# A change to a kernel

A Trainium2 kernel in raw Bass. Each change is traced through the code before it is run; then its result is given, and at the end why.

## The inputs

From the reference program:

~~~python
D_MODEL = 1024
BATCH = 1
SEQ = 256
DEPTH = 1
GRID_W = 64
CTX_LEN = 256
N_BRANCH = 3
D_BR = D_MODEL // 2
HY_ORDER = 2
HY_BANDS = 16
HY_POS_DIM = 1 + 2 * HY_BANDS
HY_FILTER_HID = 64
HY_DECAY_SLOW = 3.07
HY_DECAY_FAST = 15.35
FN_GROUPS = 4
FN_GROUP_W = D_BR // FN_GROUPS
ML_HEADS = 4
ML_HD = D_BR // ML_HEADS
ML_CHUNK = 128
ML_FGATE_LO = 3.0
ML_FGATE_HI = 6.0
P_HY = 3 * D_BR
P_FN = D_BR
P_ML = 4 * D_BR
P_MLG = 4 * ML_HEADS
P_GATE = N_BRANCH * D_MODEL
OFF_FN = P_HY
OFF_ML = OFF_FN + P_FN
OFF_MLG = OFF_ML + P_ML
OFF_GATE = OFF_MLG + P_MLG
P_TOT = OFF_GATE + P_GATE
MOE_GROUPS = 4
MOE_PER_GROUP = 4
MOE_EXPERTS = MOE_GROUPS * MOE_PER_GROUP
MOE_TOPK = 2
EXPERT_HID = D_MODEL // 4
EPS = 1e-6
DEPTH_2 = 2
HEAD_DIM = 64
D_MIX = D_MODEL
A_HEADS = (3 * D_MIX) // (8 * HEAD_DIM)
A_WIDTH = A_HEADS * HEAD_DIM
IDX_HEADS = 4
IDX_DIM = HEAD_DIM
DSA_TOPK_MAX = 256
B_HEADS = D_MIX // (4 * HEAD_DIM)
B_QK_DIM = HEAD_DIM // 2
B_WIDTH = B_HEADS * HEAD_DIM
def setup_inputs(seed=0):
    out = dict(first_inputs(seed))
    for name, value in second_inputs(seed + 1).items():
        if name != "x":
            out[name + "_2"] = value
    return out
def setup_inputs(seed=0):
    import zlib
    import numpy as np
    out = dict(_drawn_inputs(seed))
    spreads = {}
    factors = {'norm1_w': 3.059,
     'norm2_w': 5.322,
     'hy_f_freq': 3.845,
     'ml_conv_b': 8.0,
     'ml_norm_w': 5.69,
     'moe_rg_b': 8.0,
     'moe_re_b': 8.0,
     'diff_lambda_2': 3.7,
     'diff_subln_2': 8.0,
     'g_attn_2': 6.464,
     'g_ffn_2': 5.451,
     'g_final_2': 5.578}
    for name, (base, spread) in spreads.items():
        noise = np.random.default_rng([zlib.crc32(name.encode()), seed]).standard_normal(out[name].shape)
        drawn = base * np.exp(spread * noise) if base else spread * noise
        out[name] = __import__('jax').numpy.asarray(drawn.astype(out[name].dtype))
    for name, factor in factors.items():
        out[name] = (out[name] * factor).astype(out[name].dtype)
    return out
~~~

## The kernel

This version passes the check below. Parts that the changes do not touch are left out, as marked.

~~~python
import math
from contextlib import ExitStack
import concourse.bass as bass
import numpy as np
from concourse import mybir
F32 = mybir.dt.float32
I32 = mybir.dt.int32
ALU = mybir.AluOpType
ACT = mybir.ActivationFunctionType
AX = mybir.AxisListType
P = 128
T = 256
NT = T // P
D = 1024
KD = D // P
DBR = D // 2
# ... lines 17 to 27 left out
A_H, B_H, C_H, HD = 6, 4, 6, 64
# ... lines 29 to 37 left out
NS = 3
SLOT = 6144
CONST = {}
# ... lines 41 to 44 left out
    CONST[_n] = (_at, _w)
    _at += _w
NTABLE = _at
NCONST = NTABLE
# ... lines 49 to 66 left out
    for name, src, at, n in COLS:
# ... lines 68 to 91 left out
def shape_constants():
    blob = np.zeros((P, NTABLE), np.float32)
# ... lines 94 to 96 left out
    def rows(a):
# ... lines 98 to 134 left out
PASSES = ("q", "k", "kc", "v", "vc", "o", "vh", "x1", "x2", "fn")
# ... lines 136 to 141 left out
NROW = 2 * NA - 4
SUMMED_AT = 128
C_AT = {"c_ctx": 0, "c": 6, "c_2": 26}
MERGE_ORDER = (2, 1, 0)
QUAD = 4608
def unit_order():
# ... lines 148 to 155 left out
    rest = [("merge", j) for j in range(6)] + [("out1", j) for j in range(2)]
    return loads + rest, releases + rest
LOADS, RELEASES = unit_order()
STAGES = ([("moe1", 12 * G1, 1), ("in2_0", 6, 0), ("ada2", 1, 0), ("out2_0", 2, 0)]
          + NCH * [("ada2", 1, 0), ("ff", 1, 0)] + [("in2_1", 6, 0), ("out2_1", 2, 0), ("moe2", 35 * E2, 1)])
SUMS_BEFORE = {}
ADA_GROUP = {3: 0, 7: 1, NCH - 1: 2}
def half_done(sem, p, half):
    name = PASSES[p]
# ... lines 165 to 171 stand in the diff
def moe_steps(name):
    return [(j, c, w) for j in range(MOE_JOBS[name]) for c, w in enumerate(MOE_WIDTHS[name])]
def unit_plan():
    plan, n, wide = {}, 0, 0
    used, full, cfull = [0] * NCELL, [0] * NS, [0] * NCELL
    order = {unit: i + 1 for i, unit in enumerate(RELEASES)}
    at, quads = [0] * (NS * SLOT // 512), [0] * 4
    for name, j in LOADS:
        if name in ("merge", "out1"):
            s = wide % NS
            wide, full[s] = wide + 1, full[s] + 1
            span, count = range(12 * s, 12 * s + 12), full[s]
        else:
            s = min(range(4), key=lambda i: at[9 * i])
            quads[s] += 1
            span, count = range(9 * s, 9 * s + 9), quads[s]
        plan.setdefault(name, {})[j] = (s, max(at[i] for i in span), count)
        for i in span:
# ... lines 190 to 196 stand in the diff
        n += 1
        used[cell], cfull[cell] = n, cfull[cell] + 1
        return entry
    summed = {}
# ... lines 201 to 216 stand in the diff
        entries = []
        for j in range(count):
            s, j0 = wide % NS, len(plan.get(name, ((),))[0])
            entries.append((s, max(used[3 * s:3 * s + 3]), full[s] + 1))
            wide, full[s] = wide + 1, full[s] + 1
# ... lines 222 to 225 left out
            else:
                n += 1
                used[3 * s:3 * s + 3] = [n] * 3
        plan[name] = (plan.get(name, ((),))[0] + tuple(entries),)
    return plan
PLAN = unit_plan()
# ... lines 232 to 249 left out
R_AS, R_AR = 6144, 12288
R_MG, R_MA, R_MT, R_YA, R_HE, R_SE, R_ST, R_YE, R_IOTA, R_MW, R_YB, R_ROW = 0, 2048, 4096, 6144, 8192, 9728, 9920, 10944, 11968, 12096, 12288, 14400
# ... lines 252 to 255 left out
TURN_BANK = {"index": 4, "B": 4, "A0": 2, "A1": 7, "A2": 2, "C0": 2, "C1": 2, "C2": 2}
def turned_count(l, name):
    return len(TURNS) * l + list(TURNS).index(name) + 1
JOBS = [(br, h0, n, qb) for br, h0, n in (("B", 0, 4), ("B", 4, 4), ("A", 0, 4), ("A", 4, 2), ("C", 0, 4), ("C", 4, 2))
# ... lines 260 to 266 left out
TRS = ("x1", "ctx", "x2", "a0", "f0", "a1", "f1")
PAIRS, TILE = {4: (0, 2, 1, 3), 2: (0, 1)}, {4: 1, 2: 2}
LAM_INIT = [0.8 - 0.6 * math.exp(-0.3 * l) for l in range(2)]
def build(nc, A, blob_in, out):
    with ExitStack() as ctx:
        def sb(name, shape, dt=F32):
            return ctx.enter_context(nc.sbuf_tensor(name, shape, dt))
        sems = {}
        def sem(name):
            if name not in sems:
                sems[name] = ctx.enter_context(nc.semaphore(name))
            return sems[name]
        ring = sb("ring", [P, NS, SLOT])
        blob = sb("blob", [P, NCONST])
# ... lines 281 to 284 left out
        late = sb("late", [P, 2 * D])
        grow = sb("grow", [P, 2, D])
        arena = sb("arena", [P, ARENA])
        rowv = sb("rowv", [P, 2 * DBR])
# ... lines 289 to 312 left out
        dn = sb("dn", [P, 16])
# ... lines 314 to 338 left out
        h_flat = hT[:, :, :].rearrange("p k n -> p (k n)")
# ... lines 340 to 353 left out
        macc = late[:, :].rearrange("p (k n) -> p k n", k=KD)
        sgm = rowv[:, :].rearrange("p (i m n) -> p i m n", i=2, m=2)
        h3 = region(R_H3, NT, 2, 2, DBR)
        srow = region(R_SQ, 2 * DBR)
        xn2 = xn[:, :].rearrange("p (b n) -> p b n", b=NT)
        hTc = late[:, :].rearrange("p (k n) -> p k n", k=KD)
        all_ps = ps[:, :, :].rearrange("p b n -> p (b n)")
        full = [sem(f"slot{s}_full") for s in range(NS)]
# ... lines 362 to 372 stand in the diff
        one_head = [rowv[:, :].rearrange("p (h n) -> p h n", h=4), late[:, 0:D].rearrange("p (h n) -> p h n", h=4)]
        def pq(b, o, ri):
            at_ = R_PQ[b, o] + ri * DBR
            return arena[:, at_:at_ + DBR]
        def sq(b, o, ri):
            at_ = R_SQ + o * 2048 + b * 1024 + ri * DBR
            return arena[:, at_:at_ + DBR]
        rows_of = {name: nc.dram_tensor(f"rows_{name}", ((MOE_JOBS[name] - 1) * CAP, D), F32).ap() for name in MOE_JOBS}
# ... lines 381 to 387 stand in the diff
            def enter(entry):
                s, free, _ = entry
                if free:
                    sp.wait_ge(used, free)
                return s
            def columns(s, src, width, of=ring, ready=full):
                dst = of[:, s, 0:KD * width].rearrange("p (k n) -> p k n", k=KD)
                for a, b in ((0, 3), (3, 6), (6, 8)):
                    sp.dma_start(dst[:, a:b, :], src[a * P:b * P, :].rearrange("(k p) n -> p k n", p=P)).then_inc(ready[s], 16)
            def chunk(s, wg, wu, wd):
                for i, w in enumerate((wg, wu)):
                    sp.dma_start(ring[:, s, i * 2048:(i + 1) * 2048].rearrange("p (k n) -> p k n", k=KD),
                                 w.rearrange("(k p) n -> p k n", p=P)).then_inc(full[s], 16)
                sp.dma_start(ring[:, s, 4096:SLOT].rearrange("p (k n) -> p k n", k=2),
                             wd.rearrange("(k p) n -> p k n", p=P)).then_inc(full[s], 16)
            def straight(name, j):
                if (name, j) in SUMS_BEFORE:
                    sp.wait_ge(sem("ada_sum"), len(SUMMED) + SUMS_BEFORE[name, j])
# ... lines 406 to 426 left out
            def gate_and_branch(s, j):
                k, half = MERGE_ORDER[j // 2], j % 2
                src = A["w_in"][0, :, GATE0 + (2 * k + half) * 512:GATE0 + (2 * k + half + 1) * 512]
                dst = ring[:, s, 0:4096].rearrange("p (k n) -> p k n", k=KD)
                for a in (0, 4):
                    sp.dma_start(dst[:, a:a + 4, :],
                                 src[a * P:(a + 4) * P, :].rearrange("(k p) n -> p k n", p=P)).then_inc(full[s], 16)
                sp.dma_start(ring[:, s, 4096:SLOT].rearrange("p (k n) -> p k n", k=NBR),
                             A["w_branch"][0, k, :, half * 512:(half + 1) * 512].rearrange("(k p) n -> p k n", p=P)
# ... lines 436 to 438 left out
            done = {}
            g1, u1, d1 = A["moe_w_gate"][0], A["moe_w_up"][0], A["moe_w_down"][0]
            g2, u2, d2 = A["w_exp_gate_2"][0], A["w_exp_up_2"][0], A["w_exp_down_2"][0]
            def gate_up_cell(name, step, k):
# ... lines 443 to 451 stand in the diff
                    else:
                        sp.dma_start(dst, w2[job, rows, base:base + width]).then_inc(cell_full[cell], 16)
            def down_cell(name, step, m):
# ... lines 455 to 468 stand in the diff
                    if step < len(steps):
                        for k in range(KD):
                            gate_up_cell(name, step, k)
                    if step:
                        for m in range(steps[step - 1][2] // 256):
                            down_cell(name, step - 1, m)
            moe_cells("moe1")
            for name, n, _ in STAGES[1:-1]:
# ... lines 477 to 479 left out
            moe_cells("moe2")
            for b in range(NT):
                sp.wait_ge(sem("y_final"), b + 1)
                sp.dma_start(out[0, b * P:(b + 1) * P, :], xn2[:, b, :]).then_inc(sem("stored"), 16)
            sp.wait_ge(sem("stored"), 16 * NT)
# ... lines 485 to 491 stand in the diff
            pool.dma_start(rowv[:, :], A["b_in"][0, ML0 + 2 * DBR:MLG0].partition_broadcast(P)).then_inc(sem("rows_in"), 16)
            pool.dma_start(mlnw[:, :], A["ml_norm_w"][0].partition_broadcast(P)).then_inc(sem("rows_in"), 16)
            pool.dma_start(rb1[:, 0:4], A["moe_rg_b"][0].partition_broadcast(P)).then_inc(sem("rows_in"), 16)
            pool.dma_start(rb1[:, 4:20], A["moe_re_b"][0].partition_broadcast(P)).then_inc(sem("rows_in"), 16)
            pool.dma_start(rw[:, :, 0:4], A["moe_rg_w"][0].rearrange("(k p) n -> p k n", p=P)).then_inc(sem("rows_in"), 16)
            pool.dma_start(rw[:, :, 4:20], A["moe_re_w"][0].rearrange("(k p) n -> p k n", p=P)).then_inc(sem("rows_in"), 16)
            pool.dma_start(subln[:, :, :].rearrange("p a b -> p (a b)"),
                           A["diff_subln_2"].rearrange("a b -> (a b)").partition_broadcast(P)).then_inc(sem("rows_in"), 16)
            pool.dma_start(posi[:, :], A["positions_2"][0].rearrange("(b p) -> p b", p=P), allow_slow_non_contiguous=True).then_inc(sem("rows_in"), 16)
            pool.wait_ge(sem("hy_u"), 3)
            pool.dma_start(lamr[:, :, :, :].rearrange("p a b c -> p (a b c)"),
                           A["diff_lambda_2"].rearrange("a b c -> (a b c)").partition_broadcast(P)).then_inc(sem("rows_in"), 16)
            for name in ("moe1", "moe2"):
                for r0 in range(0, MOE_JOBS[name] * CAP, T):
# ... lines 506 to 513 stand in the diff
                pool.wait_ge(sem("flag"), i + 1)
                over = pool.value_load(flags[P - 1:P, i:i + 1], min_val=0, max_val=1)
                with pool.If(over > 0):
                    pool.drain()
                with pool.Else():
                    pool.wait_ge(sem(f"{name}_index"), 1)
                    pool.wait_ge(sem(f"{name}_sorted"), 16 * n_filled[name])
                    for t_ in range(picked[name]):
                        for b in range(NT):
                            pool.indirect_dma_start(sorted_of[name][:, :],
# ... lines 524 to 532 stand in the diff
                    for t_ in range(picked[name]):
                        for b in range(NT):
                            dst = region((R_YA, R_YB)[t_], NT, D)[:, b, :]
                            pool.indirect_dma_start(dst, None, rows_of[name][:, :],
# ... lines 537 to 540 left out
        def _(pe):
            mm = nc.tensor.matmul
            def busy(n, bank, at=0):
                for _ in range(n):
                    mm(ps[:, bank, at:at + T], const("ones"), blob[:, 0:T], start=True, stop=True)
            def unit(entry):
                s, _, n = entry
# ... lines 548 to 557 left out
            def ada_columns(g):
                pe.wait_ge(sem("strip_in"), STRIPS_1 + g + 1)
                rows = region(R_AR, 512)
# ... lines 561 to 570 left out
            def strip_rows(i):
# ... lines 572 to 574 left out
                s, _, n = PLAN[name][0][u]
# ... lines 576 to 578 left out
                at, rows = (0, 32) if i < 4 else (C_AT["c" if name == "ada0" else "c_2"] - (i - 4), NROW)
# ... lines 580 to 584 left out
                last.then_inc(sem("strip_mm") if i < 4 or i == LAST_STRIP else used, 1)
            def strip_columns(i):
                name, u = ADA_UNITS[i]
                s = PLAN[name][0][u][0]
                if i in SUMMED:
                    pe.wait_ge(sem("ada_sum"), SUMMED.index(i) + 1)
# ... lines 591 to 600 left out
                for m in range(4):
                    if i == LAST_STRIP:
                        dst = ps[:, 3, o + m:o + m + 4 * NROW - 3:4]
                    else:
                        dst = ps[:, 3, o + n * m:o + n * m + n]
                    last = mm(dst, quads[:, s, 4096 + m * P:4096 + (m + 1) * P], w, start=True, stop=True)
                last.then_inc(used, 1)
# ... lines 608 to 635 left out
            def turn(name, bank=4, fill=(0, 0), spare=0):
                i = TRS.index(name)
                for b in range(NT):
                    busy(fill[b], spare)
                    pe.wait_ge(sem("normed"), NT * i + b + 1)
# ... lines 641 to 645 left out
            def hT_part(name, k):
                if k % 2 == 0:
                    pe.wait_ge(sem("hT_low" if k < KD // 2 else "hT_high"), 2 * TRS.index(name) + 1 + (k % 4) // 2)
# ... lines 649 to 676 left out
            def done_sem(p, last):
                if PASSES[p] in ("k", "v"):
                    last.then_inc(sem("half_mm"), 1)
                else:
                    last.then_inc(used, 1)
            def piece(p, i):
                s, _, n = entries[IN1_UNIT[PASSES[p]]]
# ... lines 684 to 725 left out
            def gate_rows_in():
                pe.wait_ge(sem("rows_in"), 16 * N_ROWS_IN)
# ... lines 728 to 734 left out
            def gates_apart():
                pe.wait_ge(sem("ml_ready"), 2)
                pe.wait_ge(sem("rows_in"), 16 * N_ROWS_IN)
# ... lines 738 to 858 left out
            def branch_of(n):
# ... lines 860 to 870 left out
                if n % 2:
                    last.then_inc(used, 1)
# ... lines 873 to 949 left out
            def out_proj(name, src, ready=None):
                slots_ = [0, 0]
                for b in range(NT):
                    for half, entry in enumerate(PLAN[name][0]):
# ... lines 954 to 960 left out
                        if b:
                            last.then_inc(used, 1)
                    if b == 0:
                        last.then_inc(sem("first_rows_mm"), 1)
            def chunk_mm(s, n, first, last_, src=hT, cols=T, base=4, group=None):
# ... lines 966 to 988 left out
                m_.then_inc(used, 1)
            def moe_mm(name, i):
# ... lines 991 to 993 left out
                he, actT, actT8 = region(R_HE, 2, KD, CAP), region(R_MT, 2, 4, T), region(R_MT, 8, T)
                per_e = 4 if name == "moe1" else 1
# ... lines 996 to 1002 left out
                pe.wait_ge(sem("flag"), i + 1)
                over = pe.value_load(flags[P - 1:P, i:i + 1], min_val=0, max_val=1)
                def gate_up(k, entry, n, blocks, src, base, count):
                    cell = entry[0]
# ... lines 1007 to 1013 stand in the diff
                    last.then_inc(used, 1)
                def down(m, entry, rows, blocks, bank, opens, closes, count):
                    cell = entry[0]
                    pe.wait_ge(cell_full[cell], count)
                    for r in range(2):
                        o = (2 * m + r) * 32
# ... lines 1020 to 1038 stand in the diff
                            last = nc.tensor.transpose(ps[0:CAP, x0 + 2, b * P:(b + 1) * P], sel[:, b, :], ident)
                    if name == "moe1" and j == 0:
                        pe.wait_ge(sem("weighted"), 1)
                    for t_ in range(NB if name == "moe1" else 0):
# ... lines 1043 to 1052 left out
                def small():
                    gather(0, 3)
                    gathered = 1
                    for s in range(len(steps) + 1):
# ... lines 1057 to 1062 left out
                        job, c, width = steps[s] if s < len(steps) else (jobs, 0, 0)
# ... lines 1064 to 1135 left out
            def router(name, i):
                for r in range(2):
                    pe.wait_ge(sem("hT_high" if r else "hT_low"), 2 * TRS.index(name) + 2)
# ... lines 1139 to 1153 left out
            for l in range(2):
# ... lines 1155 to 1159 left out
                def project(j, b, ks):
# ... lines 1161 to 1171 left out
                    if ks[-1] == KD - 1:
                        if b:
                            last.then_inc(used, 1)
                        else:
                            last.then_inc(sem("projected"), 1)
                whole, first, second = range(KD), range(KD // 2), range(KD // 2, KD)
# ... lines 1178 to 1197 left out
                def scores(j):
# ... lines 1199 to 1202 left out
                    for k in range(n):
# ... lines 1204 to 1206 left out
                        else:
                            i, tile = PAIRS[n][k], TILE[n] * k
                            h = h0 + i
                            rows = slice(64 * (h % 2), 64 * (h % 2) + 64)
# ... lines 1211 to 1345 left out
                        pe.wait_ge(sem("yT_late"), l + 1)
                out_proj(f"out2_{l}", hT, rows_turned)
                turn(f"f{l}", fill=(0, 6))
                if l == 0:
# ... lines 1350 to 1356 stand in the diff
            moe_mm("moe2", 1)
        @block.scalar
        def _(act):
            ac = nc.scalar.activation
            def sqrt_of(i, width, src, dst):
                act.wait_ge(sem("ms"), i)
                ac(dst, src, ACT.Sqrt).then_inc(sem("std"), 1)
            def row_std(src, b, at, scale=1.0):
                ac(region(R_MA, D), src[:, b, :], ACT.Square, scale=scale, accum_out=st[:, at + b:at + b + 1])
                act.drain()
                ac(st[:, at + 2 + b:at + 3 + b], st[:, at + b:at + b + 1], ACT.Sqrt, scale=1.0 / D, bias=const("eps")
# ... lines 1368 to 1376 left out
            act.dma_start(colv[:, :], A["columns"][:, :]).then_inc(sem("cols_in"), 16)
            act.dma_start(blob[:, 0:NEARLY], blob_in[:, 0:NEARLY]).then_inc(sem("ident_in"), 16)
            act.dma_start(h_flat[0:64, 0:NFILT], A["filter"][:, :]).then_inc(sem("filter_in"), 16)
            act.dma_start(x[:, :, :], A["x"][0].rearrange("(b p) d -> p b d", p=P)).then_inc(sem("x_in"), 16)
            act.dma_start(fw3, A["hy_f_w3"][0]).then_inc(sem("w3_in"), 16)
            act.dma_start(late[:, :].rearrange("p (b d) -> p b d", b=NT),
                          A["ctx"][0].rearrange("(b p) d -> p b d", p=P)).then_inc(sem("ctx_in"), 16)
            act.dma_start(blob[:, NEARLY:NFILTER], blob_in[:, NEARLY:NFILTER]).then_inc(sem("spectra_tables_in"), 16)
# ... lines 1385 to 1402 left out
            act.wait_ge(sem("filter_a"), 1)
            ac(fb, fa, ACT.Sin).then_inc(sem("filter_h"), 1)
            strip_in(0)
            sqrt_of(1, 2, st[:, 0:2], std)
# ... lines 1407 to 1413 stand in the diff
            for b in range(NT):
                ac(region(R_EXP + 2048 * b, 2048), region(R_DEC, 2048), ACT.Exp, scale=const("tneg")[:, b:b + 1]).then_inc(sem("decay"), 1)
            strip_in(2)
            strip_in(3)
            act.wait_ge(sem("gains"), 1)
            turned(1, hT, ga, mod)
            targets = {"q": (z[:, ZQ:ZQ + 4], 16), "k": (z[:, ZK:ZK + 4], 20), "kc": (kc, 20), "vh": (z[:, 0:4], 0),
                       "x1": (z[:, 4:8], 4), "x2": (z[:, 8:12], 8), "fn": (z[:, ZFN:ZFN + 4], 12)}
            def z_in(name, half):
                p = PASSES.index(name)
                act.wait_ge(*half_done(sem, p, half))
                dst, b0 = targets[name]
# ... lines 1426 to 1516 left out
            def moe_silu(name, i):
# ... lines 1518 to 1529 left out
                def small():
                    he_in(0, 3)
                    for s in range(len(steps) + 1):
                        a0, x0 = 3 * (s % 2), 3 * ((s + 1) % 2)
                        if s < len(steps):
                            job, c, width = steps[s]
                            if c == final and job + 1 < jobs:
                                he_in(job + 1, x0)
                            act.wait_ge(used, gu[s][-1][3])
                            for t_ in range(NB):
                                if s:
                                    act.wait_ge(sem(f"{name}_act"), NB * (s - 1) + t_ + 1)
                                ac(sg[:, t_, 0:width // 4], ps[:, a0 + t_, 0:width // 4], ACT.Silu).then_inc(sem(f"{name}_silu"), 1)
                        if s and steps[s - 1][1] == final:
                            j = steps[s - 1][0]
                            act.wait_ge(used, dn[s - 1][-1][3])
# ... lines 1546 to 1551 left out
                            if j < jobs - 1:
                                act.wait_ge(sem(f"{name}_ye"), 2 * (j + 1))
                                act.dma_start(rows_of[name][j * CAP:(j + 1) * CAP, :], ye[0:CAP, :]).then_inc(sem(f"{name}_stored"), 16)
                def large_silu(rounds, s):
                    act.wait_ge(used, rounds * units + gu[s][-1][3])
# ... lines 1557 to 1560 left out
                def large_rows(rounds, s):
                    act.wait_ge(used, rounds * units + dn[s][-1][3])
# ... lines 1563 to 1587 left out
            act.wait_ge(sem("rows_in"), 16 * N_ROWS_IN)
# ... lines 1589 to 1597 left out
            for l in range(2):
# ... lines 1599 to 1601 left out
                def project_in(j, b):
                    c, w = IN2_COLS[j]
                    if b:
                        act.wait_ge(used, USED[f"in2_{l}"][j])
# ... lines 1606 to 1608 left out
                def heads_in(name):
                    i0, i1 = TURNS[name]
                    act.wait_ge(sem("fm_mm"), turned_count(l, name))
                    at = TURN_BANK[name] * 512
                    ac(region(R_FM, NFM * T)[:, i0 * T:i1 * T], all_ps[:, at:at + (i1 - i0) * T], ACT.Copy).then_inc(sem("fm_in"), 1)
                def exps(j):
                    _, _, n, qb = JOBS[j]
# ... lines 1616 to 1621 left out
                def probs_in(j):
# ... lines 1623 to 1625 left out
                    dst, src_ = pt[:, 0:heads * 2 * P], all_ps[:, 3072:3072 + heads * 2 * P]
                    if qb == 0:
                        dst, src_ = (t.rearrange("p (h s n) -> p h s n", s=2, n=P)[:, :, 0, :] for t in (dst, src_))
                    ac(dst, src_, ACT.Copy).then_inc(sem("pt_in"), 1)
# ... lines 1630 to 1679 left out
                def rows_in(n, ks, bank):
# ... lines 1681 to 1703 left out
        def _(dve):
# ... lines 1705 to 1720 left out
            def ada_sum(name, u):
                s, _, n = PLAN[name][0][u]
# ... lines 1723 to 1739 left out
            v.memset(dn[:, :], 0.0).then_inc(sem("act_ready"), 2)
            def rstd(i, src):
# ... lines 1742 to 1744 left out
                v.tensor_scalar(st[:, 0:2], st[:, 0:2], 1.0 / D, EPS, ALU.mult, ALU.add).then_inc(sem("ms"), 1)
# ... lines 1746 to 1748 left out
            def norm_rows(i, src):
                rstd(i, src)
                for b in range(NT):
                    v.tensor_scalar(xn2[:, b, :], src[:, b, :], st[:, 4 + b:5 + b], None, ALU.mult).then_inc(sem("normed"), 1)
# ... lines 1753 to 1760 left out
            def block_rows(count, b):
# ... lines 1762 to 1764 left out
                v.tensor_scalar(xn2[:, b, :], x[:, b, :], st[:, 4 + b:5 + b], None, ALU.mult).then_inc(sem("normed"), 1)
# ... lines 1766 to 1776 left out
            v.tensor_scalar(st[:, 0:2], st[:, 0:2], 1.0 / D, EPS, ALU.mult, ALU.add).then_inc(sem("ms"), 1)
# ... lines 1778 to 1781 left out
            for b in range(NT):
                v.tensor_scalar(xn2[:, b, :], x[:, b, :], st[:, 4 + b:5 + b], None, ALU.mult).then_inc(sem("normed"), 1)
# ... lines 1784 to 1831 left out
            def v_in(name, b):
# ... lines 1833 to 1835 left out
                v.tensor_tensor(v1[:, sb0 + b, :, 0:P], ps[:, b, :].rearrange("p (h n) -> p h n", h=NH),
                                rowv[:, 0:DBR].rearrange("p (h n) -> p h n", h=NH), ALU.add).then_inc(sem("vo_in"), 1)
            def o_in(b):
                dve.wait_ge(*half_done(sem, PASSES.index("o"), b))
                v.tensor_tensor(og[:, b, :], ps[:, b, :], rowv[:, DBR:2 * DBR], ALU.add).then_inc(sem("vo_in"), 1)
# ... lines 1841 to 1880 left out
            dve.wait_ge(sem("rows_in"), 16 * N_ROWS_IN)
# ... lines 1882 to 1925 left out
            dve.wait_ge(sem("rows_in"), 16 * N_ROWS_IN)
# ... lines 1927 to 1958 left out
            for j in range(8):
# ... lines 1960 to 1972 left out
                if j in (3, 5, 7):
                    fence()
                    conv_hy(j - 3, j - 2, (j + 11) // 2)
                    if j == 5:
                        v.memset(dn[:, 12:13], 0.0).then_inc(sem("hy_u"), 1)
            head_out(7)
            dve.wait_ge(used, USED["ada1"][NA - 1])
# ... lines 1980 to 2005 left out
            def merge(n):
                half = (n // 2) % 2
                dve.wait_ge(sem("mg_sig"), n + 1)
                if n % 2:
                    dve.wait_ge(used, USED["merge"][n // 2])
# ... lines 2011 to 2066 left out
            v.tensor_copy(grow[:, :, :].rearrange("p a n -> p (a n)"), all_ps[:, 2048:4096]).then_inc(sem("gaterow_in"), 1)
            merge(8)
            dve.wait_ge(sem("rows_in"), 16 * (N_ROWS_IN + 1))
# ... lines 2070 to 2092 left out
            def gate_rows(a):
# ... lines 2094 to 2098 left out
                v.tensor_copy(grow[:, :, :].rearrange("p a n -> p (a n)"), all_ps[:, 2048:4096]).then_inc(sem("gaterow_in"), 1)
# ... lines 2100 to 2104 left out
            def out_add(stage, i, count):
                dve.wait_ge(sem("first_rows_mm"), i)
                add_gated(0, 0, D, all_ps[:, 0:D], 0).then_inc(sem("block_in"), 1)
                block_rows(count, 0)
                for half in range(2):
                    dve.wait_ge(used, USED[stage][half])
# ... lines 2111 to 2181 left out
            def weights2():
                dve.wait_ge(sem("rt_exp"), 2)
                top2_weights(E2, None, comb[:, :, 0:E2])
                v.memset(dn[:, 12:13], 0.0).then_inc(sem("weighted"), 1)
# ... lines 2186 to 2191 left out
            def moe_act(name, i, between, ahead):
# ... lines 2193 to 2201 left out
                v.tensor_scalar(flags[:, i:i + 1], rt[:, 0, 64:65], float(CAP), None, ALU.is_gt).then_inc(sem("flag"), 1)
# ... lines 2203 to 2217 left out
                def he_in(j, x0):
# ... lines 2219 to 2227 left out
                    v.memset(dn[:, 4:5], 0.0).then_inc(sem(f"{name}_he"), 1)
# ... lines 2229 to 2231 left out
                def index():
                    if name == "moe1":
                        hot = [msk[:, :, 0:jobs]]
                    else:
                        hot = [rt[:, :, 48:48 + jobs], rt[:, :, 56:56 + jobs]]
                    v.tensor_scalar(w_all[:, 0, 0:jobs], iota[:, 0:jobs], float(CAP), -float(CAP) - 1.0, ALU.mult, ALU.add)
                    fence()
                    v.tensor_tensor(pos[:, :, 0:jobs], slots[:, :, 0:jobs],
                                    bc(w_all[:, 0, 0:jobs].unsqueeze(1), P, NT, jobs), ALU.add)
                    fence()
                    for t_, h in enumerate(hot):
                        for b in range(NT):
                            v.tensor_tensor_reduce(w_all[:, 1, 0:jobs], h[:, b, 0:jobs], pos[:, b, 0:jobs], 1.0, 0.0,
                                                   ALU.mult, ALU.add, rowx[:, 2 * t_ + b:2 * t_ + b + 1])
                            fence()
                    v.tensor_copy(rowj[:, 0:NT * len(hot)], rowx[:, 0:NT * len(hot)])
                    fence()
                    for t_, h in enumerate(hot):
                        for b in range(NT):
                            v.tensor_tensor_reduce(w_all[:, 1, 0:jobs - 1], h[:, b, 0:jobs - 1], pos[:, b, 0:jobs - 1], 1.0, 0.0,
                                                   ALU.mult, ALU.add, rowx[:, 2 * t_ + b:2 * t_ + b + 1])
                            v.tensor_scalar(roww[:, 2 * t_ + b:2 * t_ + b + 1], h[:, b, jobs - 1:jobs], -1.0, 1.0, ALU.mult, ALU.add)
                            fence()
                            if name == "moe2":
                                v.tensor_tensor(roww[:, 2 * t_ + b:2 * t_ + b + 1], roww[:, 2 * t_ + b:2 * t_ + b + 1],
                                                rt[:, b, 35 + t_:36 + t_], ALU.mult)
                    n = NT * len(hot)
                    v.tensor_copy(rowi[:, 0:n], rowx[:, 0:n]).then_inc(sem(f"{name}_index"), 1)
                    fence()
                def small():
                    he_in(0, 3)
                    index()
                    for s in range(len(steps) + 1):
                        a0, x0 = 3 * (s % 2), 3 * ((s + 1) % 2)
                        if s < len(steps):
                            job, c, width = steps[s]
# ... lines 2268 to 2282 left out
                        if s and steps[s - 1][1] == final:
                            dve.wait_ge(used, down_[s - 1][-1][3])
# ... lines 2285 to 2308 left out
                def rows_in():
# ... lines 2310 to 2337 left out
                def large():
# ... lines 2339 to 2358 left out
                    for b in range(NT):
                        add_gated(b, 0, D, ya[:, b, :], 1).then_inc(sem("block_in"), 1)
                        between(b)
                with dve.If(over > 0):
                    large()
                with dve.Else():
# ... lines 2365 to 2370 stand in the diff
                v.reciprocal(st[:, 4 + b:5 + b], st[:, 2 + b:3 + b]).then_inc(sem("row_scaled"), 1)
                fence()
            def last_scaled(b):
                fence()
                v.tensor_tensor(xn2[:, b, :], x[:, b, :], late[:, D:2 * D], ALU.mult)
# ... lines 2376 to 2378 left out
                dve.wait_ge(sem("row_std"), 13 + b)
                v.reciprocal(st[:, 4 + b:5 + b], st[:, 2 + b:3 + b])
                fence()
                v.tensor_scalar(xn2[:, b, :], xn2[:, b, :], st[:, 4 + b:5 + b], None, ALU.mult).then_inc(sem("y_final"), 1)
# ... lines 2383 to 2389 stand in the diff
            moe_act("moe1", 0, first_scaled, second_mod)
            for b in range(NT):
                v.tensor_scalar(x[:, b, :], xn2[:, b, :], st[:, 4 + b:5 + b], None, ALU.mult)
                dve.wait_ge(sem("row_std"), 4 + 2 * b)
                v.reciprocal(st[:, 12 + b:13 + b], st[:, 10 + b:11 + b])
                fence()
                v.tensor_scalar(xn2[:, b, :], x[:, b, :], st[:, 12 + b:13 + b], None, ALU.mult).then_inc(sem("normed"), 1)
            for l in range(2):
# ... lines 2398 to 2400 left out
                def rotate(units, off, heads, w, half, f):
                    dve.wait_ge(sem("pj_in"), 12 * l + 2 * units)
                    rows = pj[:, :, off:off + heads * w].rearrange("p b (h n) -> p b h n", n=w)
                    x1, x2 = rows[:, :, :, 0:half], rows[:, :, :, half:2 * half]
# ... lines 2405 to 2411 left out
                    v.tensor_tensor(x2, t_[2], t_[3], ALU.add).then_inc(sem("roped"), 1)
# ... lines 2413 to 2456 left out
                def gate_part_in(i):
                    dve.wait_ge(sem("gaterow_mm"), 2 + 4 * l + i)
                    v.tensor_copy(grow[:, i // 2, (i % 2) * 512:(i % 2 + 1) * 512], ps[:, 2, :]).then_inc(sem("gaterow_in"), 1)
# ... lines 2460 to 2492 left out
                def outputs_in(j):
# ... lines 2494 to 2500 left out
                    dst = xn2[:, qb, c:c + heads * HD].rearrange("p (h n) -> p h n", n=HD)
# ... lines 2502 to 2588 left out
                if l == 0:
# ... lines 2590 to 2598 left out
                    add_gated(0, 0, D, all_ps[:, 2048:2048 + D], 1).then_inc(sem("block_in"), 1)
                    dve.wait_ge(used, USED["ff"][NCH - 1])
                    add_gated(1, 0, D, all_ps[:, 2048 + D:4096], 1).then_inc(sem("block_in"), 1)
# ... lines 2602 to 2631 left out
~~~

## The check

Each version is built for the chip and then run in the instruction-level simulator with its race detector on. The run must end, and the outputs must be finite and agree with the reference within bounds. A version can fail by a data race, a semaphore race, a deadlock, NaN or inf, wrong values, a read of memory that it has not written, or a refusal by the build. The simulator fills memory that was never written with NaN and refuses most reads of bytes that still belong to an earlier tile. The race detector takes semaphore waits and drains, with what follows from them, as order. Queue order serves between TensorE's matmuls and transposes, except in the row-tile case below; on another engine it does not order a compute instruction's write after an earlier compute instruction's read, whatever the distance. It also counts as data races, when nothing orders them, two engines on one PSUM bank and 32-partition quadrant, reads included; two matmuls from different row tiles of one tiling mode into one bank and quadrant; and two Pool instructions in which different Q7 cores both read or both write the same 16 partitions, the cores being counted from each operand's start partition. A wait on an engine's compute instruction covers its earlier compute instructions. Most reads of SBUF or PSUM bytes last written under another tensor's name are refused, padding included.

## Change 1, to the kernel above

~~~diff
--- before.py
+++ after.py
@@ -165,7 +165,7 @@
     if half and name not in ("k", "v"):
         return sem("units_used"), USED["in1"][IN1_UNIT[name]]
     return sem("half_mm"), sum(1 + (PASSES[i] in ("k", "v")) for i in range(p)) + 1 + half
-NCELL, CELL = 9, NS * SLOT // 9
+NRING, NCELL, CELL = 9, 12, NS * SLOT // 9
 CAP, NB = 96, 3
 MOE_WIDTHS = {"moe1": (4 * E1H,), "moe2": (1024, 1024, 768)}
 MOE_JOBS = {"moe1": G1, "moe2": E2}
@@ -190,7 +190,7 @@
             at[i] = order[name, j]
     plan = {name: (tuple(units[j] for j in sorted(units)),) for name, units in plan.items()}
     n = len(RELEASES)
-    used = [max(at[4 * c:4 * c + 4]) for c in range(NCELL)]
+    used = [max(at[4 * c:4 * c + 4]) for c in range(NRING)] + [order["out1", 0]] * (NCELL - NRING)
     def narrow(cell):
         nonlocal n
         entry = (cell, used[cell], cfull[cell] + 1, n + 1)
@@ -201,16 +201,18 @@
     for name, count, body in STAGES:
         if body:
             steps = moe_steps(name)
-            first, at, gu, dn = 3 * (wide % NS), 0, [], []
+            first, at, gu, dn = 0, 0, [], []
+            turn = [(3 * (wide % NS) + c) % NRING for c in range(NRING)]
+            turn = turn[0:3] + [NRING, NRING + 1] + turn[3:] + [NRING + 2]
             for s in range(len(steps) + 1):
                 if name == "moe2" and s and (s - 1) % 3 == 0:
                     first, at = (first + KD) % NCELL if s == 1 else first, 0
                 if s < len(steps):
-                    gu.append([narrow((first + at + k) % NCELL) for k in range(KD)])
+                    gu.append([narrow(turn[(first + at + k) % NCELL]) for k in range(KD)])
                     at += KD
                 if s:
                     m = steps[s - 1][2] // 256
-                    dn.append([narrow((first + at + k) % NCELL) for k in range(m)])
+                    dn.append([narrow(turn[(first + at + k) % NCELL]) for k in range(m)])
                     at += m
             plan[name] = (gu, dn)
             continue
@@ -362,11 +364,17 @@
         quad_full = [sem(f"quad{s}_full") for s in range(4)]
         quads = ring[:, :, :].rearrange("p s n -> p (s n)").rearrange("p (s n) -> p s n", s=4)
         cell_full = [sem(f"cell{c}_full") for c in range(NCELL)]
-        cells = ring[:, :, :].rearrange("p s n -> p (s n)").rearrange("p (c n) -> p c n", c=NCELL)
+        in_ring = ring[:, :, :].rearrange("p s n -> p (s n)").rearrange("p (c i n) -> p c i n", c=NRING, i=2)
+        def table_half(name):
+            o, _ = CONST[name]
+            return blob[:, o:o + D]
+        spare = ((table_half("cs"), table_half("ict")), (table_half("cl"), table_half("from")), (rowv[:, :], grow[:, 0, :]))
+        def half_cell(cell, i):
+            return in_ring[:, cell, i, :] if cell < NRING else spare[cell - NRING][i]
         DMA2 = 32
         used = sem("units_used")
         DMA3 = 48
-        N_ROWS_IN = 10
+        N_ROWS_IN = 11
         scores_of = region(R_ST, T)
         def sm_of(j):
             return region(SM_AT[SM_CELL[j]], 4, T)
@@ -381,7 +389,8 @@
         picked = {"moe1": 1, "moe2": 2}
         sorted_of = {name: nc.dram_tensor(f"sorted_{name}", (MOE_JOBS[name] * CAP, D), F32).ap() for name in MOE_JOBS}
         n_filled = {name: -(-MOE_JOBS[name] * CAP // T) for name in MOE_JOBS}
-        fetch = [blob[0:CAP, CONST[name][0]:CONST[name][0] + D] for name in ("cs", "ict")]
+        fetch = [h_flat[0:CAP, i * D:(i + 1) * D] for i in range(2)]
+        by_products = {"moe1": 2, "moe2": 1}
         block = ctx.enter_context(nc.Block())
         @block.sync
         def _(sp):
@@ -443,9 +452,11 @@
                 job, c, width = moe_steps(name)[step]
                 cell, free, _, _ = PLAN[name][0][step][k]
                 sp.wait_ge(used, free)
+                if cell == NCELL - 1:
+                    sp.wait_ge(sem("normed"), NT * TRS.index("x2" if name == "moe1" else "f1") + NT)
                 rows, base = slice(k * P, (k + 1) * P), 1024 * c
                 for i, (w1, w2) in enumerate(((g1, g2), (u1, u2))):
-                    dst = cells[:, cell, i * width:(i + 1) * width]
+                    dst = half_cell(cell, i)[:, 0:width]
                     if name == "moe1":
                         sp.dma_start(dst.rearrange("p (e n) -> p e n", e=4),
                                      w1[4 * job:4 * job + 4, rows, :].rearrange("e p n -> p e n")).then_inc(cell_full[cell], 16)
@@ -455,14 +466,15 @@
                 job, c, width = moe_steps(name)[step]
                 cell, free, _, _ = PLAN[name][1][step][m]
                 sp.wait_ge(used, free)
-                dst = cells[:, cell, :].rearrange("p (r n) -> p r n", r=2)
+                if cell == NCELL - 1:
+                    sp.wait_ge(sem("normed"), NT * TRS.index("x2" if name == "moe1" else "f1") + NT)
                 base = 1024 * c
                 for r in range(2):
                     if name == "moe1":
                         src = d1[4 * job + m, r * P:(r + 1) * P, :]
                     else:
                         src = d2[job, base + (2 * m + r) * P:base + (2 * m + r + 1) * P, :]
-                    sp.dma_start(dst[:, r, :], src).then_inc(cell_full[cell], 16)
+                    sp.dma_start(half_cell(cell, r), src).then_inc(cell_full[cell], 16)
             def moe_cells(name):
                 steps = moe_steps(name)
                 for step in range(len(steps) + 1):
@@ -485,7 +497,7 @@
         @block.gpsimd
         def _(pool):
             pool.dma_start(region(R_DEC, 2048), A["hy_decay"][0].rearrange("o d c -> (o d c)").partition_broadcast(P)
-                           ).then_inc(sem("decay_in"), 16)
+                           ).then_inc(sem("rows_in"), 16)
             pool.wait_ge(sem("half_mm"), 2)
             pool.dma_start(blob[:, NFILTER:NCONST], blob_in[:, NFILTER:NCONST]).then_inc(sem("rows_in"), 16)
             pool.dma_start(wmlg[:, :, :].rearrange("p k n -> p (k n)"), A["gate_columns"][:, :]).then_inc(sem("rows_in"), 16)
@@ -506,8 +518,8 @@
                     r1 = min(r0 + T, MOE_JOBS[name] * CAP)
                     pool.dma_start(sorted_of[name][r0:r1, :], A["x"][0, 0:r1 - r0, :]).then_inc(sem(f"{name}_sorted"), 16)
             pool.wait_ge(sem("turned"), 6)
-            pool.dma_start(late[:, 0:D], A["norm_f_w"].partition_broadcast(P)).then_inc(sem("late_in"), 16)
-            pool.dma_start(late[:, D:2 * D], A["g_final_2"].partition_broadcast(P)).then_inc(sem("late_in"), 16)
+            pool.dma_start(late[:, 0:D], A["norm_f_w"].partition_broadcast(P)).then_inc(sem("rows_in"), 16)
+            pool.dma_start(late[:, D:2 * D], A["g_final_2"].partition_broadcast(P)).then_inc(sem("rows_in"), 16)
             pool.wait_ge(sem("router_mm"), 1)
             pool.dma_start(rw[:, :, 0:E2], A["w_router_2"][0].rearrange("(k p) n -> p k n", p=P)).then_inc(sem("rows_in"), 16)
             for i, name in enumerate(("moe1", "moe2")):
@@ -524,9 +536,9 @@
                                                     bass.IndirectOffsetOnAxis(ap=rowj[:, 2 * t_ + b:2 * t_ + b + 1], axis=0),
                                                     xn2[:, b, :], None).then_inc(sem(f"{name}_sorted"), 16)
                     pool.wait_ge(sem(f"{name}_sorted"), 16 * (n_filled[name] + NT * picked[name]))
-                    for j in range(1, MOE_JOBS[name]):
-                        if j >= 2:
-                            pool.wait_ge(sem(f"{name}_fetched"), 16 * (j - 1))
+                    for j in range(by_products[name], MOE_JOBS[name]):
+                        if j > by_products[name]:
+                            pool.wait_ge(sem(f"{name}_fetched"), 16 * (j - by_products[name]))
                             pool.wait_ge(sem(f"{name}_gathered"), j - 1)
                         pool.dma_start(fetch[j % 2], sorted_of[name][j * CAP:(j + 1) * CAP, :]).then_inc(sem(f"{name}_fetched"), 16)
                     pool.wait_ge(sem(f"{name}_stored"), 16 * (MOE_JOBS[name] - 1))
@@ -1007,7 +1019,7 @@
                     pe.wait_ge(cell_full[cell], count)
                     for t_ in range(blocks):
                         for j in range(2):
-                            w = cells[:, cell, 4 * j * n:4 * (j + 1) * n].rearrange("p (b q c) -> p q b c", q=4, c=32)
+                            w = half_cell(cell, j)[:, 0:4 * n].rearrange("p (b q c) -> p q b c", q=4, c=32)
                             for q in range(4):
                                 last = mm(ps[32 * q:32 * q + 32, base + t_, j * n:(j + 1) * n], src[:, k, 32 * t_:32 * t_ + 32],
                                           w[:, q], start=k == 0 and j == 0, stop=k == KD - 1 and j == 1)
@@ -1020,19 +1032,20 @@
                         for t_ in range(blocks):
                             for q in range(4):
                                 last = mm(ps[32 * q:32 * q + 32, bank + t_ // 2, (t_ % 2) * 256:(t_ % 2 + 1) * 256],
-                                          rows[:, t_, o:o + 32], cells[:, cell, r * D + q * 256:r * D + (q + 1) * 256],
+                                          rows[:, t_, o:o + 32], half_cell(cell, r)[:, q * 256:(q + 1) * 256],
                                           start=opens and r == 0 and t_ % 2 == 0,
                                           stop=closes and r == 1 and (t_ % 2 == 1 or t_ == blocks - 1))
                     last.then_inc(used, 1)
                 def gather(j, x0):
                     pe.wait_ge(sem(f"{name}_sel"), j + 1)
-                    if j:
-                        pe.wait_ge(sem(f"{name}_fetched"), 16 * j)
+                    fetched = j - by_products[name] + 1
+                    if fetched > 0:
+                        pe.wait_ge(sem(f"{name}_fetched"), 16 * fetched)
                     for k in range(KD):
                         dst = ps[:, x0 + k // 4, (k % 4) * CAP:(k % 4 + 1) * CAP]
-                        if j:
+                        if fetched > 0:
                             last = nc.tensor.transpose(dst, fetch[j % 2][:, k * P:(k + 1) * P], ident[0:CAP, 0:CAP])
-                        for b in range(NT if j == 0 else 0):
+                        for b in range(NT if fetched <= 0 else 0):
                             last = mm(dst, xn2[:, b, k * P:(k + 1) * P], sel[:, b, :], start=b == 0, stop=b == NT - 1)
                     if j == jobs - 1:
                         for b in range(NT):
@@ -1350,7 +1363,7 @@
                     for c, entry in enumerate(PLAN["ff"][0]):
                         s = unit(entry)
                         chunk_mm(s, 2 * c + 2, c == 0, c == NCH - 1, group=ADA_GROUP.get(c))
-            pe.wait_ge(sem("rows_in"), 16 * (N_ROWS_IN + 2))
+            pe.wait_ge(sem("rows_in"), 16 * (N_ROWS_IN + 4))
             busy(2, 0)
             router("f1", 1)
             busy(6, 0)
@@ -1407,7 +1420,7 @@
             act.wait_ge(sem("filter_a"), 2)
             ac(fc, fa, ACT.Sin).then_inc(sem("filter_h"), 1)
             strip_in(1)
-            act.wait_ge(sem("decay_in"), 16)
+            act.wait_ge(sem("rows_in"), 16)
             act.wait_ge(sem("ident_in"), 16)
             ac(region(R_DEC, 2048), region(R_DEC, 2048), ACT.Abs)
             act.drain()
@@ -2365,6 +2378,8 @@
                     small()
                 fence()
             def first_scaled(b):
+                if b == 0:
+                    dve.wait_ge(sem("rows_in"), 16 * (N_ROWS_IN + 4))
                 fence()
                 v.tensor_tensor(xn2[:, b, :], x[:, b, :], late[:, 0:D], ALU.mult)
                 dve.wait_ge(sem("row_std"), 3 + 2 * b)
@@ -2383,7 +2398,6 @@
             out_add("out1", 1, 1)
             norm_columns(3, hT, ga[:, 8:16], mod[:, 24:32])
             router1()
-            dve.wait_ge(sem("late_in"), 32)
             def second_mod():
                 ada_first(1, "ga0")
                 ada_rest(1, "gf0")
~~~

### Trace

1. Hunks in order.
   - Cell constants: NCELL 9 to 12, NRING 9 for ring cells.
   - unit_plan: `used` gains three entries, and `turn` orders the cells.
   - Views: `half_cell` puts cells 9 to 11 in blob tables cs/ict, cl/from, and in rowv plus `grow[:, 0, :]`. N_ROWS_IN goes 10 to 11.
   - `fetch` moves from blob to `h_flat`; `by_products` is new.
   - SP: cell DMAs use `half_cell`, and cell 11 also waits on `normed`.
   - Pool: the decay and two late DMAs now increment `rows_in`; the fetch loop starts at `by_products`.
   - PE: the operands of gate_up, down and gather change; the wait becomes N_ROWS_IN+4.
   - ACT: the decay wait is on `rows_in`.
   - DVE: the late wait moves into first_scaled.

2. Count of `rows_in`. Decay is 1; blob, wmlg, rowv, mlnw, two rb1, two rw, subln and posi are ten more: 11 = N_ROWS_IN. lamr is 12 (N+1), the late pair 13 and 14, the layer-2 rw 15 (N+4). PE waits for 16*(N+4) = 240, which is the whole total. DVE in first_scaled waits for the same. The totals agree.

3. Can ACT's `rows_in` >= 16 be met by another DMA than decay? Pool issues the second one only after `pool.wait_ge(sem("half_mm"), 2)`. A q or k half needs hT, and ACT's `turned(1, hT, ga, mod)` comes after its `rows_in` wait in its own program. PE waits on hT_low and hT_high before its first half. Thus half_mm = 2 follows the ACT wait, and only decay can be outstanding there. The body of `turned` is left out; the printed order is enough for x1.

4. Can DVE's 16*(N+1) = 192, after `merge(8)`, be met by the late pair in place of lamr? The late DMAs wait for `turned` >= 6, which is the x2 turn; that needs `normed` from out_add's block_rows, later in DVE's program. The waits at N_ROWS_IN on PE and DVE have only lamr behind them, held by `hy_u` >= 3, and that gate is unchanged. No new mixing appears.

5. The removed `late_in` wait: who reads `late` between router1 and first_scaled? second_mod begins with ada_first and ada_rest. The printed reader is `v.tensor_tensor(xn2[:, b, :], x[:, b, :], late[:, 0:D], ALU.mult)`, behind the new wait at b = 0. The b = 1 call and last_scaled follow on DVE. The wait needs the rw DMA, held only by router_mm 1, which PE gives before the experts. No cycle.

6. Plan by hand. Six merge units and two out1 units make wide = 8, so the next slot is 2 and `turn` = 6,7,8, 9,10, 0,1,2,3,4,5, 11. out1 held slots 0 and 1, that is cells 0 to 5. moe1 step 0 gate/up takes positions 0–7 (cells 6,7,8,9,10,0,1,2). Step 1 takes 8–15 (3,4,5,11,6,7,8,9), and the downs of step 0 take 16–19 (10,0,1,2). Each `narrow` carries the cell's previous unit as its free value and cfull+1 as count, and SP issues in the same order: gate/up of the step, then downs of the step before. For moe2, a middle job has 24+11 = 35 cells, 35 mod 12 = 11; the reset of `at` to 0 skips one position, which only changes balance. Later wide stages take `max(used[3*s:3*s+3])`, indices 0–8, the ring.

7. Does cell 11 block SP for ever? At moe1 position 11 SP waits for normed 2*2+2 = 6; at moe2 for 2*6+2 = 14. Both come from out_add, whose weights SP queued earlier. They precede the experts, so the waits end.

8. Sizes. A ring half is 18432/18 = 1024 floats; rowv is 2*512 = 1024, `grow[:, 0, :]` 1024, each table slice D = 1024. Width 768 uses `[:, 0:768]`, and PE reads `[:, 0:4*n]` with n = 192. SP's i = 0/1 and PE's j = 0/1 name the same halves; for downs r names both. The widths of cl and from are in left-out lines.

9. Are rowv and grow free under cell 11? rowv holds biases and sgm, work of the first block, and one_head, work of the two layers between moe1 and moe2. out_add calls `add_gated(..., 0)` before block_rows increments `normed`; experts use argument 1, the other half of grow. normed 6 and 14 thus put DVE's reads of half 0 before the DMA. Later `gate_part_in` writes grow with DVE past moe_act, where DVE waited on `used` for the last downs, after PE's cell reads. The second whole-grow copy, in gate_rows, has no printed call; the count `2 + 4 * l + i` in gate_part_in leaves one gate-row matmul before the layers, which is the copy before merge(8).

10. Are the tables free? Cells 9 and 10 wait for out1 unit 0, a PE increment after merge. PE reads of cs, ict and cl and DVE reads of from by the first block precede it. cs and ict were already overwritten in moe1. Any later reader of cl or from would be in left-out lines; no printed line has one.

11. Fetch into hT. Pool waits for `flag`, `{name}_index` and the sorted DMAs. flag comes from DVE after the router, whose matmuls read hT after both ACT and DVE halves were waited for. So the DMA write follows hT's writers and readers. The write and PE's read are both under hT's own name, and CAP = 96 rows of 2048 columns hold two 1024 buffers. Small experts read xn2, sel and he, not hT; the large branch has `pool.drain()` only, so no fetch runs there. The following turn overwrites hT after PE's fetch transposes, since it waits for later PE work.

12. Fetch counts. moe1: jobs 2 and 3. j = 2 goes at once into buffer 0; j = 3 waits fetched 16 and gathered 2, into buffer 1. PE for j = 2 waits 16*(2-2+1) = 16, for j = 3 waits 32. moe2: j = 1 at once, j = 2 waits 16 and gathered 1; PE waits 16*j. One DMA is outstanding on the semaphore at a time, so no count is ambiguous.

13. moe1 job 1 now comes by `mm(dst, xn2[:, b, k*P:...], sel[:, b, :])`. Is sel made for job 1? PE waits `{name}_sel` >= j+1 for every job, so DVE signals per job; the lines that fill sel are left out. xn2 stays intact until the adds before first_scaled at the end. The accumulation pair start b == 0, stop b == 1 runs column block by column block, each block's two matmuls adjacent, so a later start disturbs no open group.

14. Weighing. The riskiest new access is cell 11's DMA over rowv and grow; the `normed` wait closes it. The semaphore merge closes through half_mm and turned. What remains is sel of job 1 and the tables cl and from, both in left-out lines with no printed contradiction. The forecast is a pass.

Verdict before the run: it passes the check (chance of passing: 72 in 100).

### Result

The version passed the check.

## Why change 1 passed

A near version failed with a semaphore race:

~~~text
SemaphoreRace: DVE (I-23167) waits for semaphore $124 rows_in >= 224, which can be met by Pool (I-1414) (incremented it to 208), Pool (I-1415) (incremented it to 224) and also by Pool (I-1415) (incremented it to 224), Pool (I-1417) (incremented it to 240): on hardware the wait may pass after either.
~~~

From that version to this one:

~~~diff
--- before.py
+++ after.py
@@ -2379,4 +2379,6 @@
                 fence()
             def first_scaled(b):
+                if b == 0:
+                    dve.wait_ge(sem("rows_in"), 16 * (N_ROWS_IN + 4))
                 fence()
                 v.tensor_tensor(xn2[:, b, :], x[:, b, :], late[:, 0:D], ALU.mult)
@@ -2397,5 +2399,4 @@
             norm_columns(3, hT, ga[:, 8:16], mod[:, 24:32])
             router1()
-            dve.wait_ge(sem("rows_in"), 16 * (N_ROWS_IN + 3))
             def second_mod():
                 ada_first(1, "ga0")
~~~

Folding the decay load and the two `late` loads into `rows_in` is where the change could most easily break: one semaphore now counts DMAs that finish independently. By the printed Pool lines the loads number 11 up to `posi`, then `lamr` 12 (192), the `late` pair 13 and 14 (208, 224), and the `rw` reload 15 (240).

The near version waited after `router1()` for `16 * (N_ROWS_IN + 3)` = 224. The `rw` load is issued after `pool.wait_ge(sem("router_mm"), 1)`, which nothing holds behind that DVE wait, so it can be in flight together with the `late` pair. The message says 224 can be met by I-1414 and I-1415 and also by I-1415 and I-1417; by the counts these are the `late` pair and the `rw` load. The wait could pass with a `late` load still outstanding.

Here `dve.wait_ge(sem("rows_in"), 16 * (N_ROWS_IN + 4))` asks for 240, the full total, so no subset can meet it. It stands before the `late[:, 0:D]` read in `first_scaled`. The lower waits hold because the next load is gated: `half_mm` for 16, `hy_u` for 176, `turned` for 192. The rule is in the message; the Trainium skill's DMA page likewise warns about DMAs in flight sharing a semaphore.

On a chip. No chip run of this version is shown, and a pass in the simulator leaves that open.

The trace in hindsight. Step 2 decided it: 15 loads, 240 as the whole total, and DVE waiting for the same. The trace never asked whether the `rw` load could stand in for a `late` load at a lower count.

Step 14 is false in "The semaphore merge closes through half_mm and turned": those gate the waits for 16 and 192, while the `late` read is closed by the full-total wait for 240.

Step 5 is false in "held only by router_mm 1": the `rw` load also follows Pool's wait for `turned` 6.

Steps 8, 9, 10 and 13 rested partly on left-out lines: the widths of `cl` and `from`, whether `gate_rows` is called, later table readers, and the filling of `sel` for job 1. The pass settles these for the simulated run; the large branch, if not taken, is not run.

To carry over. When several DMAs are moved onto one semaphore, check for each wait whether a later DMA can already be in flight; a wait below the total is sound only if each later DMA's increment is ordered after the wait or after the increments that the wait counts, while a wait for the full total cannot be met by another subset.
